# A change to a kernel

A Trainium2 kernel in raw Bass. Each change is traced through the code before it is run; then its result is given, and at the end why.

## The inputs

From the reference program:

~~~python
D_MODEL = 1024
BATCH = 1
SEQ = 256
DEPTH = 2
HEAD_DIM = 128
MOBA_HEADS = 4
RET_HEADS = 4
MOBA_BLOCK = 256
MOBA_TOPK = 3
MOBA_QCHUNK = 32
RET_CHUNK = 128
CONV_WIDTH = 3
PEER_HEADS = 8
PEER_NKEYS = 128
PEER_NEXPERTS = PEER_NKEYS * PEER_NKEYS
PEER_TOPK = 16
PEER_DKEY = 256
PEER_TOKCHUNK = 128
ROPE_THETA = 10000.0
EPS = 1e-6
N_EVEN = (DEPTH + 1) // 2
N_ODD = DEPTH // 2
MOBA_W = MOBA_HEADS * HEAD_DIM
RET_W = RET_HEADS * HEAD_DIM
EVEN_SPLITS = (MOBA_W, MOBA_W, MOBA_W, RET_W, RET_W, RET_W, RET_W)
EVEN_IN = sum(EVEN_SPLITS)
EVEN_OUT_IN = MOBA_W + RET_W
DEPTH_2 = 1
N_META = 16
BLOCK = 128
PAD_FRONT = BLOCK - N_META
HEAD_DIM_2 = 64
FOX_HEADS = 8
SWA_Q_HEADS = 8
SWA_KV_HEADS = 2
WINDOW = 128
N_BUCKETS = 32
MAX_DISTANCE = 128
D_FF = 2816
NEG = -1e30
FORGET_BIAS_INIT = 2.0
FOX_W = FOX_HEADS * HEAD_DIM_2
SWA_QW = SWA_Q_HEADS * HEAD_DIM_2
SWA_KVW = SWA_KV_HEADS * HEAD_DIM_2
D_IN = 3 * FOX_W + FOX_HEADS + SWA_QW + 2 * SWA_KVW + 2 * D_MODEL
def setup_inputs(seed=0):
    out = dict(first_inputs(seed))
    for name, value in second_inputs(seed + 1).items():
        if name != "x":
            out[name + "_2"] = value
    return out
def setup_inputs(seed=0):
    import zlib
    import numpy as np
    out = dict(_drawn_inputs(seed))
    spreads = {}
    factors = {'norm_ffn': 4.555,
     'forget_bias_2': 38.912,
     'fox_q_norm_2': 3.734,
     'fox_k_norm_2': 4.102,
     'swa_q_norm_2': 5.887,
     'swa_k_norm_2': 5.759,
     'swa_sinks_2': 8.0}
    for name, (base, spread) in spreads.items():
        noise = np.random.default_rng([zlib.crc32(name.encode()), seed]).standard_normal(out[name].shape)
        drawn = base * np.exp(spread * noise) if base else spread * noise
        out[name] = __import__('jax').numpy.asarray(drawn.astype(out[name].dtype))
    for name, factor in factors.items():
        out[name] = (out[name] * factor).astype(out[name].dtype)
    return out
~~~

## The kernel

This version passes the check below. Parts that the changes do not touch are left out, as marked.

~~~python
from contextlib import ExitStack
import numpy as np
import concourse.bass as bass
from concourse import mybir
ALU = mybir.AluOpType
ACT = mybir.ActivationFunctionType
AX = mybir.AxisListType
F32 = mybir.dt.float32
F32R = mybir.dt.float32r
F16 = mybir.dt.float16
U32 = mybir.dt.uint32
P = 128
D = 1024
K = D // P
S = 256
META = 16
TA = META + S
XS = slice(META, TA)
ALL = slice(0, TA)
NT = S // P
EPS = 1e-6
NEG = -1e30
HEADS = 4
RING = 4
AHEAD = 2
HELD = 40
HALF = 64
NKEYS = 128
# ... lines 29 to 32 left out
CHUNKS = NKEYS
FF = 2816
FC = FF // P
# ... lines 36 to 41 left out
EVEN_ITEMS = [("proj", 0)]
# ... lines 43 to 55 left out
MOBA_ITEMS = attention_items(HEADS * NT)
RET_ITEMS = [("inner", 0), ("inner", 1), ("outer", 0), ("inner", 2), ("outer", 1), ("gate", 0), ("inner", 3), ("outer", 2), ("gate", 1), ("outer", 3)]
RET_ITEMS += [("mean", j) for j in range(HEADS)] + [("gate", 2), ("gate", 3)]
ODD_ITEMS = [(kind, c) for c in range(K) for kind in ("cgate", "value", "bgate")]
FFN_ITEMS = [(kind, c) for c in range(FC) for kind in ("ffgate", "ffup")]
# ... lines 61 to 73 left out
BRANCH_ITEMS = [(kind, c) for c in range(K) for kind in ("foxout", "swaout")]
SEGMENTS = [("up", None, 0, 24), ("upcoef", None, 24, 16), ("pair", 0, 40, 40), ("pair", 40, 80, 8),
# ... lines 76 to 81 stand in the diff
    if _j == 5:
        QUERY_ITEMS.append(("rstd", 0))
# ... lines 84 to 87 left out
SLOTS_OF = {"up": 1, "upcoef": 1, "pair": 2, "down": 1}
STAGES = [("norm0", 1), ("even", len(EVEN_ITEMS)), ("ret", len(RET_ITEMS)), ("moba", len(MOBA_ITEMS)),
# ... lines 90 to 102 stand in the diff
W0 = {}
_n = 0
for _name, _count in STAGES:
    W0[_name] = _n
# ... lines 107 to 109 left out
    def linear(name, items, kinds, array, first=0):
        base[name] = len(slots)
        n = first
        for i, (kind, j) in enumerate(items):
# ... lines 114 to 131 left out
        for x, (kind, e, h, steps) in enumerate(SEGMENTS):
# ... lines 133 to 152 left out
SLOTS, SLOT0 = plan_slots()
# ... lines 154 to 169 left out
        self.sem, self.n = sem, 0
    def up(self):
        self.n += 1
        return 1
def build(nc, a):
    with ExitStack() as ctx:
        def sb(name, shape, dt=F32):
            return ctx.enter_context(nc.sbuf_tensor(name, shape, dt))
        def sem(name):
            return ctx.enter_context(nc.semaphore(name))
        stream = sb("stream", [P, K, TA])
        normed_parts = [sb(f"normed_{x}", [P, K * TA + P - META], F32R) for x in ("hi", "lo")]
        normed_hi, normed_lo = [x[:, 0:K * TA].rearrange("p (k t) -> p k t", k=K) for x in normed_parts]
        ring = sb("ring", [P, RING, D])
        ring_hi = sb("ring_hi", [P, RING, D], F32R)
# ... lines 185 to 190 stand in the diff
        sub_keys = desk[:, 0:16 * NKEYS].rearrange("p (h e) -> p h e", e=NKEYS)
        rows = desk[:, :].bitcast(F16).rearrange("p (b e t) -> p b e t", b=3, t=4)
        last = product[:, :, :].rearrange("p b t -> p (b t)").bitcast(F16).rearrange("p (e t) -> p e t", t=4)
        hot_second = [rows[:, b, 0:P, :] for b in range(3)] + [rstd[:, 0:2 * P].bitcast(F16).rearrange("p (e t) -> p e t", t=4)]
        hot_first = [rows[:, b, P:P + HALF, :] for b in range(3)] + [last[:, 0:HALF, :]]
        hot_gated = [x.rearrange("p (x e) t -> p x e t", x=2) for x in [rows[:, b, P + HALF:P + 3 * HALF, :] for b in range(3)] + [last[:, HALF:3 * HALF, :]]]
        with nc.sbuf_tensor("gate_b", [P, K, S], F32) as gate_b:
            pass
# ... lines 199 to 204 stand in the diff
        keys4 = sb("keys4", [P, NKEYS, 4], F16)
        small = sb("small", [P, 16])
        ranks = sb("ranks", [P, TOPK, 4], F16)
        with nc.sbuf_tensor("arena", [P, ARENA], F32) as arena:
            pass
        arena_parts = sb("arena_parts", [P, ARENA], F32R)
        acc = ctx.enter_context(nc.psum_tensor("acc", [P, 4, 512], F32))
        work = ctx.enter_context(nc.psum_tensor("work", [P, 4, 512], F32))
        def cst(name, rows=P):
            lo, hi = CONST[name]
            return const[0:rows, lo:hi]
# ... lines 216 to 222 stand in the diff
            at = used.get(group, 0)
            used[group] = at + n
            assert used[group] <= ARENA, group
            v = arena[:, at:at + n]
            names = "abcd"[:len(shape)]
            if len(shape) > 1:
                v = v.rearrange(f"p ({' '.join(names)}) -> p {' '.join(names)}",
                                **{x: s for x, s in zip(names[1:], shape[1:])})
            return v
# ... lines 232 to 246 left out
        cg = view("odd", [2, S])
        u_pad = view("odd", [2, S + 2])
        y_tmp = view("odd", [2, 2, S])
        used["peer"] = HELD * S
        query = view("peer", [16, S])
# ... lines 252 to 268 left out
        coef = arena[:, HELD * S:].rearrange("p (t e) -> p t e", e=HALF)
# ... lines 270 to 275 stand in the diff
        qk2ms = view("mix", [3, TA])
        bias2 = view("mix", [NT, FOXH, TA])
# ... lines 278 to 295 left out
        x_in, early_in, meta_in = sem("x_in"), sem("early_in"), sem("meta_in")
# ... lines 297 to 299 left out
        bank_free = [sem(f"bank_free{b}") for b in range(4)]
        chunk_ready, chunk_used = sem("chunk_ready"), sem("chunk_used")
        hi_ready, lo_ready = sem("hi_ready"), sem("lo_ready")
        squares_ready, plain_ready, lead_ready = sem("squares_ready"), sem("plain_ready"), sem("lead_ready")
        square_used, raw_lead, raw_ready = sem("square_used"), sem("raw_lead"), sem("raw_ready")
        coef_read, hots_used = sem("coef_read"), sem("hots_used")
        stream_block = sem("stream_block")
        normed_ready, stream_ready = sem("normed_ready"), sem("stream_ready")
# ... lines 308 to 315 left out
        ff_ready = sem("ff_ready")
        qksq_ready, qkstd_ready, qk2_ready = sem("qksq_ready"), sem("qkstd_ready"), sem("qk2_ready")
# ... lines 318 to 323 stand in the diff
        stored = sem("stored")
        vec = Tally(sem("vec_step"))
        own = Tally(sem("act_step"))
        def done(w):
            return bank_done[w % 4], w // 4 + 1
        def freed(w):
            return bank_free[w % 4], w // 4 + 1
        def plain(n, k, cols):
            return gate_b[:, k, :] if n in (1, 3) else normed[:, k, cols]
# ... lines 333 to 352 left out
        def product3(pe, out, n, k, hi, lo, start, stop, **more):
            m = n % RING
            w_hi, w_lo = ring_hi[:, m, k * P:(k + 1) * P], ring_lo[:, m, k * P:(k + 1) * P]
            pe.matmul(out, w_hi, hi, start=start, stop=False, **more)
            pe.matmul(out, w_hi, lo, start=False, stop=False, **more)
            return pe.matmul(out, w_lo, hi, start=False, stop=stop, **more)
# ... lines 359 to 366 left out
        def _(sp):
# ... lines 368 to 400 left out
            sp.dma_start(a["out"], stream[:, :, XS]).then_inc(stored, 16)
            sp.wait_ge(stored, 16)
        @block.gpsimd
# ... lines 404 to 412 stand in the diff
                    split_lo(pool, n)
            pool.wait_ge(stream_ready, 5)
            pool.memset(table[:, :], NEG).then_inc(memset_done, 1)
# ... lines 416 to 422 stand in the diff
                             (sinks[:, :], a["sinks"].partition_broadcast(P)),
                             (small[0:FOXH, 4:5], a["forget_bias"])]:
                pool.dma_start(dst, src).then_inc(const2_in, 16)
            pool.wait_ge(table_ready, 2)
            pool.dma_start(a["scratch"].rearrange("q h d -> h q d"),
                           table_out[0:FOXH, :].unsqueeze(1).to_broadcast([FOXH, P, DTAB])).then_inc(table_stored, 16)
# ... lines 429 to 435 left out
        def _(pe):
            def norm(n, cols):
                w = W0[f"norm{n}"]
                wait_bank(pe, w)
                width = cols.stop - cols.start
                if n in SUMMED:
                    pe.wait_ge(square_used, (K - 1) * (SUMMED.index(n) + 1))
# ... lines 443 to 449 stand in the diff
                width = cols.stop - cols.start
                wait_bank(pe, w)
                pe.wait_ge(lo_ready, n + 1)
# ... lines 453 to 465 stand in the diff
                            mm.then_inc(bank_done[(w + x) % 4], 1)
# ... lines 467 to 492 left out
            def even():
                w, n = W0["even"], SLOT0["even"]
# ... lines 495 to 501 stand in the diff
                    elif kind == "rot":
                        pe.wait_ge(*freed(W0["even"] + EVEN_ITEMS.index(("proj", j))))
                        wait_bank(pe, w)
                        pe.matmul(work[:, w % 4, 0:S], cst("rot"), qk1raw[:, j % 2, :], start=True, stop=True).then_inc(bank_done[w % 4], 1)
# ... lines 506 to 568 left out
            def peer(l):
                n = SLOT0[f"query{l}"]
                for i, (kind, j) in enumerate(QUERY_ITEMS):
                    w = W0[f"query{l}"] + i
                    if kind == "query":
                        if j == 0:
                            raw_queries(w, n, l)
                        elif j > 1:
                            project(w, n, slice(0, S), raw_hi, raw_lo)
# ... lines 578 to 584 stand in the diff
                    else:
# ... lines 586 to 593 left out
                def up(n, w, i=0, slots=4, step=1, coef_item=None):
                    pe.wait_ge(bank_free[w % 4], i * step + w // 4)
                    pe.wait_ge(lo_ready, i * slots + (n + 1))
                    for k in range(K):
                        mm = product3(pe, work[:, w % 4, 0:S], n, k, normed_hi[:, k, XS], normed_lo[:, k, XS], k == 0, k == K - 1)
                        if coef_item is not None and k == K // 2 - 1:
                            coefficients(*coef_item, i)
                    mm.then_inc(bank_done[w % 4], 1)
# ... lines 602 to 610 stand in the diff
                    for b in range(2):
                        pe.wait_ge(hots_ready, i * 16 + (2 * count + b + 1))
                        for t in range(4):
                            y = 4 * b + t
                            for x in range(2):
                                at = (2 * count + b) % 4
# ... lines 617 to 623 stand in the diff
                        for t in range(NT):
# ... lines 625 to 650 left out
                    if tail:
# ... lines 652 to 664 stand in the diff
            def mix():
                w0, n = W0["mix"], SLOT0["mix"]
                for i, (kind, j) in enumerate(MIX_ITEMS):
# ... lines 668 to 670 left out
                    if kind == "forget":
                        wait_bank(pe, w)
                        for k in range(K):
                            mm = pe.matmul(work[0:FOXH, w % 4, 0:TA], w_forget[:, k, :], normed[:, k, ALL], start=(k == 0), stop=(k == K - 1))
# ... lines 675 to 681 stand in the diff
                    elif kind == "mean":
                        wait_bank(pe, w)
                        pe.wait_ge(qksq_ready, j + 1)
                        pe.matmul(work[:, w % 4, 0:width], cst("inv_half"), qk2sq[:, j % 3, 0:width], start=True, stop=True).then_inc(bank_done[w % 4], 1)
# ... lines 686 to 726 left out
            def attend():
# ... lines 728 to 730 left out
                for i, (kind, u) in enumerate(ATT_ITEMS):
# ... lines 732 to 753 left out
                    else:
# ... lines 755 to 763 left out
                        for b in range(NT + 1):
                            rows, t = min(P, TA - b * P), max(b - 1, 0)
# ... lines 766 to 778 left out
            linear("evenout", lambda k: normed_hi[:, k, XS], lambda k: normed_lo[:, k, XS], S,
# ... lines 780 to 799 stand in the diff
            def split_to(n):
                while ahead[0] < len(SLOTS) and ahead[0] <= n + AHEAD:
                    split_hi(act, ahead[0])
                    ahead[0] += 1
            def norm(n, cols, written, beside=lambda k: None):
                w = W0[f"norm{n}"]
                width = cols.stop - cols.start
                for k in range(K):
                    if n in SUMMED:
                        break
                    act.wait_ge(*written(k))
                    act.activation(normed[:, k, cols], stream[:, k, cols], ACT.Square).then_inc(squares_ready, 1)
                if n == 0:
# ... lines 813 to 824 stand in the diff
            def split_and_square(name, n, cols, widths=1):
# ... lines 826 to 889 left out
            def peer(l):
# ... lines 891 to 893 left out
                def first_queries(k):
                    if k == 0:
                        split_to(n + 1)
                    elif k in (3, 4):
                        empty(w + k - 3, query[:, k - 3, :], work[:, (w + k - 3) % 4, 0:S])
# ... lines 899 to 904 stand in the diff
                    if kind == "query":
# ... lines 906 to 929 left out
                for x, (kind, e, h, steps) in enumerate(SEGMENTS):
# ... lines 931 to 960 left out
                    else:
# ... lines 962 to 967 stand in the diff
                    if kind == "cgate":
                        w = W0["odd"] + i
                        if c >= 2:
                            act.wait_ge(*freed(W0["odd"] + ODD_ITEMS.index(("value", c - 2))))
                        empty(w, cg[:, c % 2, :], work[:, w % 4, 0:S])
            def feed_forward(x, cols):
# ... lines 974 to 983 stand in the diff
                for i, (kind, j) in enumerate(MIX_ITEMS):
# ... lines 985 to 1036 left out
            def attend():
                w0 = W0["att"]
                def beside(u):
                    if u < UNITS:
                        split_to(SLOT0["gates"] + u // 2)
                    if u < 20 and u % 4 == 0 and u:
                        hold_gates(u // 4 - 1)
                def turn_copy(w, u, i):
                    h, t = u // NT, u % NT
                    if h >= 2:
                        act.wait_ge(*done(w0 + ATT_ITEMS.index(("mix", h - 2))))
                    act.wait_ge(*done(w))
                    act.activation(prob2[:, h % 2, 0:t + 1, t, :], work[:, w % 4, 0:(t + 1) * P].rearrange("p (b q) -> p b q", q=P), ACT.Copy)
                    act.activation(prob2[0:META, h % 2, t + 1, t, :], work[0:META, w % 4, (t + 1) * P:(t + 2) * P], ACT.Copy).then_inc(bank_free[w % 4], 1)
                softmax(ATT_ITEMS, w0, "att", scores2, HEADS * NT, lambda u: META + P * (u % NT + 1) + (0 if u < FOXH * NT else 1), turn_copy, beside)
# ... lines 1052 to 1072 stand in the diff
            mix()
            attend()
# ... lines 1075 to 1080 left out
        def _(dve):
            def step():
                dve.wait_ge(vec.sem, vec.n)
            ahead = [0]
            def split_to(n):
                while ahead[0] < len(SLOTS) and ahead[0] <= n + AHEAD:
                    if not any(ahead[0] in r for r in POOL_SLOTS):
                        split_lo(dve, ahead[0])
                    ahead[0] += 1
            def parts(k, cols, src, ready, hi=normed_hi, lo=normed_lo):
# ... lines 1091 to 1109 stand in the diff
            def even():
                n = SLOT0["even"]
# ... lines 1112 to 1196 left out
            def add_square(n, k, cols):
                width = cols.stop - cols.start
                if n in (1, 3):
                    x = K * (n // 2) + k + 1
                    dve.wait_ge(raw_lead, x)
                    dve.scalar_tensor_tensor(raw_lo[:, k, :], stream[:, k, XS], gains[:, n, k:k + 1], raw_hi[:, k, :].bitcast(F32), ALU.mult, ALU.subtract
# ... lines 1203 to 1209 stand in the diff
            def residual(name, n, cols, scale=1.0, slots=1, squares=None):
                width = cols.stop - cols.start
                for c in range(K):
                    w = W0[name] + c
                    split_to(SLOT0[name] + (c + 1) * slots - 1)
                    dve.wait_ge(*done(w))
# ... lines 1216 to 1242 left out
            def choose(l):
# ... lines 1244 to 1255 left out
                for t in range(NT):
# ... lines 1257 to 1308 left out
                    dve.tensor_reduce(psum8[:, t, 0, :], gate, AX.X, ALU.add).then_inc(vec.sem, vec.up())
                    step()
                    dve.reciprocal(psum8[:, t, 0, :], psum8[:, t, 0, :]).then_inc(vec.sem, vec.up())
                    step()
# ... lines 1313 to 1320 stand in the diff
                    dve.wait_ge(*freed(W0[f"turn{l}"] + t))
                dve.tensor_copy(picks[:, 2, :], gate_rest).then_inc(vec.sem, vec.up())
                step()
                dve.tensor_tensor(picks[:, 3, :], gate_rest, picks[:, 2, :], ALU.subtract).then_inc(vec.sem, vec.up())
                step()
                c0 = l * CHUNKS
                def one_hots(count, tok, h0, w, i, pace=3):
                    for b in range(2):
# ... lines 1329 to 1335 left out
                        first, second = hot_first[at], hot_second[at]
# ... lines 1337 to 1355 left out
                for x, (kind, e, h, steps) in enumerate(SEGMENTS):
# ... lines 1357 to 1390 left out
                    if kind == "upcoef":
# ... lines 1392 to 1403 stand in the diff
                for i, (kind, c) in enumerate(ODD_ITEMS):
                    w = W0["odd"] + i
                    split_to(SLOT0["odd"] + i)
# ... lines 1407 to 1412 stand in the diff
                        dve.tensor_tensor(u_pad[:, b, 2:S + 2], work[:, w % 4, 0:S], cg[:, b, :], ALU.mult).then_inc(bank_free[w % 4], 1)
                        step()
                        dve.wait_ge(*freed(w))
                        dve.tensor_scalar(y_tmp[:, b, 0, :], u_pad[:, b, 0:S], conv[:, 0, c:c + 1], None, ALU.mult).then_inc(vec.sem, vec.up())
                        step()
                        dve.scalar_tensor_tensor(y_tmp[:, b, 1, :], u_pad[:, b, 1:S + 1], conv[:, 1, c:c + 1], y_tmp[:, b, 0, :], ALU.mult, ALU.add).then_inc(vec.sem, vec.up())
# ... lines 1419 to 1424 stand in the diff
                        dve.wait_ge(*freed(w))
                        parts(c, slice(0, S), y_tmp[:, b, 1, :], zy_ready, z2_hi, z2_lo)
            def feed_forward(x, cols):
# ... lines 1428 to 1435 stand in the diff
                        dve.wait_ge(*freed(w))
                        parts(c, cols, ff_hid[:, c % 2, 0:width], ff_ready, ff_hi, ff_lo)
# ... lines 1438 to 1492 left out
            def branch():
                for c in range(K):
# ... lines 1495 to 1498 left out
                    for x in range(2):
                        dve.wait_ge(*done(w + x))
                        dve.tensor_tensor(mix_t[:, b, x, :], work[:, (w + x) % 4, 0:S], gate2[x][:, c, :], ALU.mult).then_inc(bank_free[(w + x) % 4], 1)
                    for x in range(2):
                        dve.wait_ge(*freed(w + x))
                    dve.tensor_tensor(mix_y[:, b, :], mix_t[:, b, 0, :], mix_t[:, b, 1, :], ALU.add).then_inc(vec.sem, vec.up())
# ... lines 1505 to 1510 stand in the diff
                dve.memset(x[:, K * TA:].bitcast(F32), 0.0)
            split_to(-1)
# ... lines 1513 to 1516 left out
            retention()
# ... lines 1518 to 1530 stand in the diff
            mix()
# ... lines 1532 to 1537 left out
def fixed_arrays():
# ... lines 1539 to 1541 left out
    half = P // 2
# ... lines 1543 to 1557 left out
    cols = np.arange(TA)
# ... lines 1559 to 1582 left out
    gains = [x["norm_mix"][0], x["norm_ffn"][0], x["norm_mix"][1], x["norm_ffn"][1], x["final_norm"],
             x["ffn1_norm_2"][0], x["mix_norm_2"][0], x["ffn2_norm_2"][0]]
# ... lines 1585 to 1630 left out
~~~

## The check

Each version is built for the chip and then run in the instruction-level simulator with its race detector on. The run must end, and the outputs must be finite and agree with the reference within bounds. A version can fail by a data race, a semaphore race, a deadlock, NaN or inf, wrong values, a read of memory that it has not written, or a refusal by the build. The simulator fills memory that was never written with NaN and refuses most reads of bytes that still belong to an earlier tile. The race detector takes semaphore waits and drains, with what follows from them, as order. Queue order serves between TensorE's matmuls and transposes, except in the row-tile case below; on another engine it does not order a compute instruction's write after an earlier compute instruction's read, whatever the distance. It also counts as data races, when nothing orders them, two engines on one PSUM bank and 32-partition quadrant, reads included; two matmuls from different row tiles of one tiling mode into one bank and quadrant; and two Pool instructions in which different Q7 cores both read or both write the same 16 partitions, the cores being counted from each operand's start partition. A wait on an engine's compute instruction covers its earlier compute instructions. Most reads of SBUF or PSUM bytes last written under another tensor's name are refused, padding included.

## Change 1, to the kernel above

~~~diff
--- before.py
+++ after.py
@@ -76,6 +76,7 @@
             ("down", 48, None, 16), ("upcoef", None, 88, 16), ("pair", 64, 104, 16), ("pair", 80, 120, 8),
             ("down", 88, None, 32), ("down", 120, None, 8)]
 SUMMED = [1, 3, 6, 7]
+NORMS = [0, 1, 3, 6, 7]
 QUERY_ITEMS = []
 for _j in range(16):
     QUERY_ITEMS.append(("query", _j))
@@ -90,13 +91,13 @@
           ("evenout", K)]
 for _l in range(2):
     if _l == 1:
-        STAGES += [("norm2", 1), ("odd", len(ODD_ITEMS)), ("oddout", K)]
+        STAGES += [("odd", len(ODD_ITEMS)), ("oddout", K)]
     STAGES += [(f"norm{2 * _l + 1}", 1), (f"query{_l}", len(QUERY_ITEMS))]
     for _x, (_kind, _e, _h, _steps) in enumerate(SEGMENTS):
         if _x == 1:
             STAGES += [(f"turn{_l}", 2)]
         STAGES += [(f"expert{_l}.{_x}", _steps * ITEMS_OF[_kind])]
-STAGES += [("norm4", 1), ("norm5", 1), ("ffn1", len(FFN_ITEMS)), ("ffn1out", K),
+STAGES += [("ffn1", len(FFN_ITEMS)), ("ffn1out", K),
            ("norm6", 1), ("mix", len(MIX_ITEMS)), ("att", len(ATT_ITEMS)),
            ("branch", len(BRANCH_ITEMS)), ("mixout", K),
            ("norm7", 1), ("ffn2", len(FFN_ITEMS)), ("ffn2out", K)]
@@ -185,6 +186,7 @@
         ring_lo = sb("ring_lo", [P, RING, D], F32R)
         const = sb("const", [P, N_CONST])
         rstd = sb("rstd", [P, TA])
+        lead_gain = sb("lead_gain", [P, 2, K])
         desk = sb("desk", [P, 3 * 2 * (P + 4 * HALF)])
         normed = desk[:, 0:K * TA].rearrange("p (k t) -> p k t", k=K)
         product = sb("product", [P, 2, S])
@@ -199,6 +201,8 @@
         weighed = sb("weighed", [P, 2, 4, S], F32R)
         square_sum = gate_b.rearrange("p k t -> p (k t)")[:, 0:TA]
         square = gate_b.rearrange("p k t -> p (k t)")[:, TA:3 * TA].rearrange("p (b t) -> p b t", b=2)
+        by_token = desk[:, 0:NT * D].rearrange("p (t d) -> p t d", t=NT)
+        spare = gate_b.rearrange("p k t -> p (k t)")[:, 3 * TA:3 * TA + S]
         gate2 = [desk[:, 0:K * S].rearrange("p (k t) -> p k t", k=K), gate_b]
         picks = sb("picks", [P, 4, S], F16)
         gate_rest = rstd[:, 0:S]
@@ -216,7 +220,8 @@
         ident, iota = cst("ident"), cst("iota")
         gains = cst("gains").rearrange("p (n k) -> p n k", k=K)
         conv = cst("conv").rearrange("p (w k) -> p w k", k=K)
-        eps_col, eps64_col = small[:, 0:1], small[:, 1:2]
+        eps_col, eps64_col, eps2_col = small[:, 0:1], small[:, 1:2], small[:, 5:6]
+        gain45, root4 = lead_gain[:, 0, :], lead_gain[:, 1, :]
         used = {}
         def view(group, shape, arena=arena):
             n = int(np.prod(shape))
@@ -270,6 +275,10 @@
         ff_hi, ff_lo = [view("ffn", [FC, TA], arena_parts) for _ in range(2)]
         ff_hid = view("ffn", [2, TA])
         ff_silu = view("ffn", [2, TA])
+        ff_gate = view("ffn", [2, TA])
+        used["lead"] = 16384
+        squares = view("lead", [K, TA])
+        squares4 = view("lead", [K, S])
         qk2 = view("mix", [QK2, TA])
         qk2raw = view("mix", [3, TA])
         qk2sq = view("mix", [3, TA])
@@ -318,6 +327,10 @@
         forget_in, forget_out, forget_ready = sem("forget_in"), sem("forget_out"), sem("forget_ready")
         table_ready, table_stored, bias_in = sem("table_ready"), sem("table_stored"), sem("bias_in")
         branch_ready = sem("branch_ready")
+        first_turned, second_turned, back_done = sem("first_turned"), sem("second_turned"), sem("back_done")
+        gains_ready, lead_hi, lead_lo, lead_square = sem("gains_ready"), sem("lead_hi"), sem("lead_lo"), sem("lead_square")
+        sum_ready, sum_done, root_ready, silu_ready = sem("sum_ready"), sem("sum_done"), sem("root_ready"), sem("silu_ready")
+        meta_scaled, square4_ready = sem("meta_scaled"), sem("square4_ready")
         gate_done, gate_free = sem("gate_done"), sem("gate_free")
         gate_ready, forget_hi, forget_lo = sem("gate_ready"), sem("forget_hi"), sem("forget_lo")
         memset_done = sem("memset_done")
@@ -404,9 +417,13 @@
         def _(pool):
             pool.memset(eps_col, EPS).then_inc(memset_done, 1)
             pool.memset(eps64_col, HD2 * EPS).then_inc(memset_done, 1)
+            pool.memset(eps2_col, EPS * EPS).then_inc(memset_done, 1)
             for x, slots in enumerate(POOL_SLOTS):
                 if x % 3 == 0:
-                    pool.wait_ge(normed_ready, K * (2 * (x // 3) + 1))
+                    if x == 0:
+                        pool.wait_ge(normed_ready, K)
+                    else:
+                        pool.wait_ge(lead_lo, K)
                     pool.dma_start(desk[:, 0:16 * NKEYS], a[f"subkey{x // 3}"]).then_inc(keys_in, 16)
                 pool.wait_ge(lo_ready, slots[0])
                 for n in slots:
@@ -416,7 +433,7 @@
             pool.memset(forget[:, :, :], 0.0).then_inc(memset_done, 1)
             for b in range(2):
                 pool.memset(prob2[:, b, 1, 0, :], 0.0).then_inc(memset_done, 1)
-            pool.wait_ge(memset_done, 6)
+            pool.wait_ge(memset_done, 7)
             for dst, src in [(mask2[:, :, :], a["foxmask"]), (w_forget[:, :, :], a["w_forget"]),
                              (neg_head[0:FOXH, :, :], a["neg_head"]),
                              (table[0:NB, :], a["table"]), (onehot[0:NB + 1, :], a["onehot"]),
@@ -443,7 +460,7 @@
                     pe.matmul(work[:, w % 4, 0:width], cst("inv_d"), square_sum[:, 0:width], start=True, stop=True).then_inc(bank_done[w % 4], 1)
                     return
                 for k in range(K):
-                    pe.wait_ge(squares_ready, K * n + k + 1)
+                    pe.wait_ge(squares_ready, K * NORMS.index(n) + k + 1)
                     mm = pe.matmul(work[:, w % 4, 0:width], cst("inv_d"), normed[:, k, cols], start=(k == 0), stop=(k == K - 1))
                 mm.then_inc(bank_done[w % 4], 1)
             def project(w, n, cols, hi=normed_hi, lo=normed_lo):
@@ -453,13 +470,13 @@
                 for k in range(K):
                     mm = product3(pe, work[:, w % 4, 0:width], n, k, hi[:, k, cols], lo[:, k, cols], k == 0, k == K - 1)
                 mm.then_inc(bank_done[w % 4], 1)
-            def project_two(w, n, cols, norm):
+            def project_two(w, n, cols, ready, count):
                 width = cols.stop - cols.start
                 wait_bank(pe, w)
                 wait_bank(pe, w + 1)
                 pe.wait_ge(lo_ready, n + 2)
                 for k in range(K):
-                    pe.wait_ge(normed_ready, K * norm + k + 1)
+                    pe.wait_ge(ready, count + k + 1)
                     for x in range(2):
                         mm = product3(pe, work[:, (w + x) % 4, 0:width], n + x, k, normed_hi[:, k, cols], normed_lo[:, k, cols], k == 0, k == K - 1)
                         if k == K - 1:
@@ -495,7 +512,7 @@
                 for kind, j in EVEN_ITEMS:
                     if kind == "proj":
                         if j == 0:
-                            project_two(w, n, XS, 0)
+                            project_two(w, n, XS, normed_ready, 0)
                         elif j > 1:
                             project(w, n, XS)
                         n += 1
@@ -578,7 +595,7 @@
                         n += 1
                     elif kind == "rstd":
                         wait_bank(pe, w)
-                        pe.wait_ge(plain_ready, K * (2 * l + 1) + 1)
+                        pe.wait_ge(plain_ready, K * (l + 1) + 1)
                         for t in range(NT):
                             mm = pe.transpose(work[:, w % 4, t * P:(t + 1) * P], rstd[:, t * P:(t + 1) * P], ident)
                         mm.then_inc(bank_done[w % 4], 1)
@@ -602,9 +619,13 @@
                 def down(n, e, i=0, slots=4):
                     pe.wait_ge(chunk_ready, i * 4 + (l * CHUNKS + e + 1))
                     pe.wait_ge(lo_ready, i * slots + (n + 1))
-                    for k in range(K):
-                        mm = product3(pe, acc[:, k // 2, (k % 2) * S:(k % 2 + 1) * S], n, k, weighed[:, 0, e % 4, :], weighed[:, 1, e % 4, :],
-                                      e == 0 and k % 2 == 0, e == CHUNKS - 1, skip_group_check=True)
+                    m = n % RING
+                    for t in range(NT):
+                        by_hi, by_lo = [weighed[:, x, e % 4, t * P:(t + 1) * P] for x in range(2)]
+                        for x, (tokens, rows) in enumerate(((by_hi, ring_hi), (by_hi, ring_lo), (by_lo, ring_hi))):
+                            for half in range(2):
+                                mm = pe.matmul(acc[:, 2 * half + t, :], tokens, rows[:, m, half * 512:(half + 1) * 512],
+                                               start=(e == 0 and x == 0), stop=(e == CHUNKS - 1 and x == 2), skip_group_check=True)
                     mm.then_inc(chunk_used, 1)
                 def coefficients(w, count, i=0, step=3):
                     pe.wait_ge(bank_free[w % 4], i * step + w // 4)
@@ -617,7 +638,7 @@
                                 mm = pe.matmul(work[:, w % 4, y * HALF:(y + 1) * HALF], hot_second[at][:, :, t], hot_gated[at][:, x, :, t], start=(x == 0), stop=(x == 1))
                         mm.then_inc(*((hots_read, 1) if b == 0 else (bank_done[w % 4], 1)))
                 built = l * 2 * S // 8
-                pe.wait_ge(normed_ready, K * (2 * l + 2))
+                pe.wait_ge(normed_ready, K * (l + 2))
                 for x, (kind, e, h, steps) in enumerate(SEGMENTS):
                     w0, base, per, step = W0[f"expert{l}.{x}"], SLOT0[f"expert{l}.{x}"], 4 * SLOTS_OF[kind], ITEMS_OF[kind]
                     def turn_picks():
@@ -652,13 +673,28 @@
                         four(steps - tail, 0)
                     if kind == "upcoef":
                         built += S // 8
+                for c in range(K):
+                    pe.wait_ge(first_turned, 2 * l + c // 4 + 1)
+                    pe.wait_ge(second_turned, 2 * l + c // 4 + 1)
+                    for t in range(NT):
+                        mm = pe.transpose(acc[:, c // 2, (c % 2) * S + t * P:(c % 2) * S + (t + 1) * P], by_token[:, t, c * P:(c + 1) * P], ident)
+                    mm.then_inc(back_done, 1)
+            def mean_square(bank, width, count):
+                pe.wait_ge(sum_ready, count)
+                pe.matmul(acc[:, bank, 0:width], cst("inv_d"), square_sum[:, 0:width], start=True, stop=True).then_inc(sum_done, 1)
             def odd():
-                project_two(W0["odd"], SLOT0["odd"], XS, 2)
+                project_two(W0["odd"], SLOT0["odd"], XS, lead_lo, 0)
                 for i in range(2, len(ODD_ITEMS)):
+                    if i == 3:
+                        mean_square(0, S, 1)
                     project(W0["odd"] + i, SLOT0["odd"] + i, XS)
-            def feed_forward(x, n_norm, cols):
-                project_two(W0[f"ffn{x}"], SLOT0[f"ffn{x}"], cols, n_norm - 1)
+            def feed_forward(x, cols):
+                project_two(W0[f"ffn{x}"], SLOT0[f"ffn{x}"], cols, *((lead_lo, K) if x == 1 else (normed_ready, 4 * K)))
                 for i in range(2, len(FFN_ITEMS)):
+                    if x == 1 and i == 3:
+                        mean_square(0, TA, 2)
+                    if x == 1 and i == 24:
+                        mean_square(1, S, 3)
                     project(W0[f"ffn{x}"] + i, SLOT0[f"ffn{x}"] + i, cols)
                 linear(f"ffn{x}out", lambda k: ff_hi[:, k, cols], lambda k: ff_lo[:, k, cols], cols.stop - cols.start,
                        lambda k: (ff_ready, FC * (x - 1) + k + 1), FC)
@@ -675,7 +711,7 @@
                         mm.then_inc(bank_done[w % 4], 1)
                     elif kind == "proj":
                         if j == 0:
-                            project_two(w, n, cols, 5)
+                            project_two(w, n, cols, normed_ready, 3 * K)
                         elif j > 1:
                             project(w, n, cols)
                         n += 1
@@ -780,20 +816,17 @@
                    lambda k: freed(W0["moba"] + MOBA_ITEMS.index(("mix", k))) if k < HEADS else (mixed_ready, k - HEADS + 1),
                    first=[0, 4, 1, 5, 2, 6, 3, 7])
             peer(0)
-            norm(2, XS)
             odd()
             linear("oddout", lambda k: z2_hi[:, k, :], lambda k: z2_lo[:, k, :], S, lambda k: (zy_ready, k + 1))
             peer(1)
-            norm(4, XS)
-            norm(5, ALL)
-            feed_forward(1, 5, ALL)
+            feed_forward(1, ALL)
             norm(6, ALL)
             mix()
             attend()
             branch()
             linear("mixout", lambda k: normed_hi[:, k, XS], lambda k: normed_lo[:, k, XS], S, lambda k: (branch_ready, k + 1))
             norm(7, XS)
-            feed_forward(2, 7, XS)
+            feed_forward(2, XS)
         @block.scalar
         def _(act):
             ahead = [0]
@@ -813,12 +846,14 @@
                     split_to(-1)
                 act.wait_ge(*done(w))
                 act.activation(rstd[:, 0:width], work[:, w % 4, 0:width], ACT.Sqrt, bias=eps_col).then_inc(bank_free[w % 4], 1)
-                if n != 4:
-                    for k in range(K):
-                        x = K * (n - (n > 4)) + k + 1
-                        act.wait_ge(plain_ready, x)
-                        act.activation(normed_hi[:, k, cols], plain(n, k, cols), ACT.Copy).then_inc(lead_ready, 1)
-                        beside(k)
+                if n == 0:
+                    act.wait_ge(gains_ready, 1)
+                    act.activation(root4, root4, ACT.Sqrt, bias=eps_col).then_inc(own.sem, own.up())
+                    act.wait_ge(own.sem, own.n)
+                for k in range(K):
+                    act.wait_ge(plain_ready, K * NORMS.index(n) + k + 1)
+                    act.activation(normed_hi[:, k, cols], plain(n, k, cols), ACT.Copy).then_inc(lead_ready, 1)
+                    beside(k)
             def split_all(name, widths=1):
                 for c in range(K):
                     split_to(SLOT0[name] + (c + 1) * widths - 1)
@@ -899,6 +934,9 @@
                     elif k == 6:
                         split_to(n + 2)
                 norm(2 * l + 1, XS, None, first_queries)
+                if l:
+                    act.wait_ge(meta_scaled, 1)
+                    act.activation(normed_hi[:, :, 0:META], product[:, 0, 0:K * META].rearrange("p (k t) -> p k t", k=K), ACT.Copy).then_inc(meta_scaled, 1)
                 n += 2
                 for i, (kind, j) in enumerate(QUERY_ITEMS):
                     w = W0[f"query{l}"] + i
@@ -962,6 +1000,27 @@
                         with act.Fori(0, steps // 4 - 1) as i:
                             four(4, i)
                 ahead[0] = SLOT0[f"expert{l}.{len(SEGMENTS) - 1}"] + SEGMENTS[-1][3] + AHEAD
+                act.wait_ge(chunk_used, (l + 1) * CHUNKS)
+                for half in range(2):
+                    act.activation(by_token[:, 0, half * 512:(half + 1) * 512], acc[:, 2 * half, :], ACT.Copy).then_inc(first_turned, 1)
+                lead_norm(l)
+            def lead_norm(l):
+                n, cols = (SLOT0["odd"], XS) if l == 0 else (SLOT0["ffn1"], ALL)
+                for k in range(K):
+                    gain = gains[:, 2, k:k + 1] if l == 0 else gain45[:, k:k + 1]
+                    act.wait_ge(stream_block, l * K + k + 1)
+                    act.activation(normed_hi[:, k, XS], stream[:, k, XS], ACT.Copy, scale=gain).then_inc(lead_hi, 1)
+                    act.activation(squares[:, k, XS], stream[:, k, XS], ACT.Square, scale=1.0 if l == 0 else root4[:, k:k + 1]).then_inc(lead_square, 1)
+                    if k == 4:
+                        split_to(n)
+                if l:
+                    act.activation(squares[:, :, 0:META], stream[:, :, 0:META], ACT.Square).then_inc(lead_square, 1)
+                split_to(n + 1)
+                act.wait_ge(sum_done, l + 1)
+                if l:
+                    act.activation(rstd[:, 0:META], acc[:, 0, 0:META], ACT.Sqrt, bias=eps_col)
+                act.activation(rstd[:, cols.stop - cols.start - S:cols.stop - cols.start], acc[:, 0, cols.stop - cols.start - S:cols.stop - cols.start], ACT.Sqrt,
+                               bias=eps_col if l == 0 else eps2_col).then_inc(root_ready, 1)
             def odd():
                 for i, (kind, c) in enumerate(ODD_ITEMS):
                     split_to(SLOT0["odd"] + i)
@@ -974,10 +1033,19 @@
                 width = cols.stop - cols.start
                 for i, (kind, c) in enumerate(FFN_ITEMS):
                     split_to(SLOT0[f"ffn{x}"] + i)
+                    if kind == "ffup" and x == 1 and c < K:
+                        act.activation(squares4[:, c, :], stream[:, c, XS], ACT.Square).then_inc(square4_ready, 1)
+                    if kind == "ffup" and x == 1 and c == 12:
+                        act.wait_ge(sum_done, 3)
+                        act.activation(spare, acc[:, 1, 0:S], ACT.Sqrt, bias=eps_col).then_inc(root_ready, 1)
                     if kind == "ffgate":
                         w = W0[f"ffn{x}"] + i
                         if c >= 2:
                             act.wait_ge(ff_ready, FC * (x - 1) + c - 1)
+                        if x == 1:
+                            act.wait_ge(*freed(w))
+                            act.activation(ff_silu[:, c % 2, :], ff_gate[:, c % 2, :], ACT.Silu).then_inc(silu_ready, 1)
+                            continue
                         empty(w, ff_silu[:, c % 2, 0:width], work[:, w % 4, 0:width], ACT.Silu)
             def mix():
                 w0, n = W0["mix"], SLOT0["mix"]
@@ -1052,21 +1120,16 @@
                 for b in range(4):
                     for x in range(2):
                         finish_gates(b, x)
-            act.wait_ge(memset_done, 2)
-            after = lambda name: lambda k: freed(W0[name] + k)
+            act.wait_ge(memset_done, 3)
             norm(0, XS, lambda k: (x_in, 16))
             even()
             retention()
             moba()
             split_and_square("evenout", 1, XS)
             peer(0)
-            norm(2, XS, lambda k: (stream_block, k + 1))
             odd()
             split_and_square("oddout", 3, XS)
             peer(1)
-            norm(4, XS, lambda k: (stream_block, K + k + 1))
-            act.wait_ge(meta_in, 16)
-            norm(5, ALL, lambda k: (stream_block, 2 * K + k + 1))
             feed_forward(1, ALL)
             split_and_square("ffn1out", 6, ALL, 3)
             norm(6, ALL, None)
@@ -1091,19 +1154,19 @@
                 dve.tensor_copy(hi[:, k, cols], src).then_inc(vec.sem, vec.up())
                 step()
                 dve.tensor_tensor(lo[:, k, cols], src, hi[:, k, cols].bitcast(F32), ALU.subtract).then_inc(ready, 1)
-            def norm(n, cols, dst=None, beside=lambda k: None):
+            def norm(n, cols, beside=lambda k: None):
                 w = W0[f"norm{n}"]
                 width = cols.stop - cols.start
                 dve.wait_ge(*freed(w))
                 dve.reciprocal(rstd[:, 0:width], rstd[:, 0:width]).then_inc(vec.sem, vec.up())
                 step()
-                first = K * (n - (n > 4))
+                first = K * NORMS.index(n)
                 for k in range(K + 1):
                     beside(k)
                     if k < K:
-                        dve.scalar_tensor_tensor(dst[:, k, cols] if dst is not None else plain(n, k, cols), stream[:, k, cols], gains[:, n, k:k + 1], rstd[:, 0:width], ALU.mult, ALU.mult
-                                                 ).then_inc(stream_block if n == 4 else plain_ready, 1)
-                    if k and n != 4:
+                        dve.scalar_tensor_tensor(plain(n, k, cols), stream[:, k, cols], gains[:, n, k:k + 1], rstd[:, 0:width], ALU.mult, ALU.mult
+                                                 ).then_inc(plain_ready, 1)
+                    if k:
                         dve.wait_ge(lead_ready, first + k)
                         dve.tensor_tensor(normed_lo[:, k - 1, cols], plain(n, k - 1, cols), normed_hi[:, k - 1, cols].bitcast(F32), ALU.subtract
                                           ).then_inc(normed_ready, 1)
@@ -1203,7 +1266,7 @@
                                              ).then_inc(raw_ready, 1)
                 if k:
                     s = (K - 1) * SUMMED.index(n) + k - 1
-                    dve.wait_ge(squares_ready, K * n + k + 1)
+                    dve.wait_ge(squares_ready, K * NORMS.index(n) + k + 1)
                     if k > 1:
                         dve.wait_ge(square_used, s)
                     dve.tensor_tensor(square_sum[:, 0:width], square_sum[:, 0:width], square[:, k % 2, 0:width], ALU.add).then_inc(square_used, 1)
@@ -1313,8 +1376,14 @@
                     dve.tensor_tensor(gate, gate, psum8[:, t, 0, :].unsqueeze(2).to_broadcast([P, PH, TOPK]), ALU.mult).then_inc(picks_ready, 1)
             def peer(l):
                 split_to(SLOT0[f"query{l}"])
-                norm(2 * l + 1, XS, None, lambda k: k == 3 and split_to(SLOT0[f"query{l}"] + 1))
+                norm(2 * l + 1, XS, lambda k: k == 3 and split_to(SLOT0[f"query{l}"] + 1))
                 split_to(SLOT0[f"query{l}"] + 2)
+                if l:
+                    dve.wait_ge(meta_in, 16)
+                    scaled = product[:, 0, 0:K * META].rearrange("p (k t) -> p k t", k=K)
+                    dve.tensor_tensor(scaled, stream[:, :, 0:META], gains[:, 5, :].unsqueeze(2).to_broadcast([P, K, META]), ALU.mult).then_inc(meta_scaled, 1)
+                    dve.wait_ge(meta_scaled, 2)
+                    dve.tensor_tensor(normed_lo[:, :, 0:META], scaled, normed_hi[:, :, 0:META].bitcast(F32), ALU.subtract).then_inc(vec.sem, vec.up())
                 choose(l)
                 split_lo(dve, SLOT0[f"expert{l}.1"])
                 for t in range(NT):
@@ -1392,12 +1461,33 @@
                         built += S // 8
                 ahead[0] = SLOT0[f"expert{l}.{len(SEGMENTS) - 1}"] + SEGMENTS[-1][3] + AHEAD
                 dve.wait_ge(chunk_used, c0 + CHUNKS)
-                for k in range(K):
-                    dve.tensor_tensor(stream[:, k, XS], stream[:, k, XS], acc[:, k // 2, (k % 2) * S:(k % 2 + 1) * S], ALU.add).then_inc(stream_block, 1)
+                for half in range(2):
+                    dve.tensor_copy(by_token[:, 1, half * 512:(half + 1) * 512], acc[:, 2 * half + 1, :]).then_inc(second_turned, 1)
+                lead_norm(l)
+            def lead_norm(l):
+                n, width = (SLOT0["odd"], S) if l == 0 else (SLOT0["ffn1"], TA)
+                for k in range(K + 1):
+                    if k < K:
+                        dve.wait_ge(back_done, l * K + 2 * (k // 2) + 2)
+                        dve.tensor_tensor(stream[:, k, XS], stream[:, k, XS], acc[:, k // 2, (k % 2) * S:(k % 2 + 1) * S], ALU.add).then_inc(stream_block, 1)
+                    if k:
+                        gain = gains[:, 2, k - 1:k] if l == 0 else gain45[:, k - 1:k]
+                        dve.wait_ge(lead_hi, l * K + k)
+                        dve.scalar_tensor_tensor(normed_lo[:, k - 1, XS], stream[:, k - 1, XS], gain, normed_hi[:, k - 1, XS].bitcast(F32), ALU.mult, ALU.subtract
+                                                 ).then_inc(lead_lo, 1)
                 dve.wait_ge(stream_block, K * (l + 1))
                 dve.engine_nop().then_inc(stream_ready, 1)
+                split_to(n)
+                dve.wait_ge(lead_square, K + l * (K + 1))
+                dve.tensor_reduce(square_sum[:, 0:width], squares[:, :, TA - width:TA].rearrange("p k t -> p t k"), AX.X, ALU.add).then_inc(sum_ready, 1)
+                split_to(n + 1)
+                dve.wait_ge(root_ready, l + 1)
+                dve.reciprocal(rstd[:, 0:width], rstd[:, 0:width]).then_inc(vec.sem, vec.up())
+                step()
+                if l == 0:
+                    dve.tensor_tensor(spare, rstd[:, 0:S], rstd[:, 0:S], ALU.mult).then_inc(vec.sem, vec.up())
+                    step()
             def odd():
-                split_to(SLOT0["odd"])
                 for b in range(2):
                     ins = dve.memset(u_pad[:, b, 0:2], 0.0)
                 ins.then_inc(vec.sem, vec.up())
@@ -1407,6 +1497,8 @@
                     b = c % 2
                     if kind == "value":
                         dve.wait_ge(*freed(w - 1))
+                        dve.tensor_tensor(cg[:, b, :], cg[:, b, :], spare, ALU.mult).then_inc(vec.sem, vec.up())
+                        step()
                         dve.wait_ge(*done(w))
                         if c >= 2:
                             dve.wait_ge(zy_ready, c - 1)
@@ -1419,6 +1511,8 @@
                         step()
                         dve.scalar_tensor_tensor(y_tmp[:, b, 0, :], u_pad[:, b, 2:S + 2], conv[:, 2, c:c + 1], y_tmp[:, b, 1, :], ALU.mult, ALU.add).then_inc(vec.sem, vec.up())
                         step()
+                        dve.tensor_tensor(y_tmp[:, b, 0, :], y_tmp[:, b, 0, :], rstd[:, 0:S], ALU.mult).then_inc(vec.sem, vec.up())
+                        step()
                     elif kind == "bgate":
                         dve.wait_ge(*done(w))
                         dve.tensor_tensor(y_tmp[:, b, 1, :], work[:, w % 4, 0:S], y_tmp[:, b, 0, :], ALU.mult).then_inc(bank_free[w % 4], 1)
@@ -1428,8 +1522,29 @@
                 width = cols.stop - cols.start
                 for i, (kind, c) in enumerate(FFN_ITEMS):
                     split_to(SLOT0[f"ffn{x}"] + i)
-                    if kind == "ffup":
-                        w = W0[f"ffn{x}"] + i
+                    w = W0[f"ffn{x}"] + i
+                    if kind == "ffgate" and x == 1:
+                        dve.wait_ge(*done(w))
+                        dve.tensor_tensor(ff_gate[:, c % 2, :], work[:, w % 4, 0:width], rstd[:, 0:width], ALU.mult).then_inc(bank_free[w % 4], 1)
+                        if c == 9:
+                            dve.wait_ge(square4_ready, K)
+                            dve.tensor_reduce(square_sum[:, 0:S], squares4[:, :, :].rearrange("p k t -> p t k"), AX.X, ALU.add).then_inc(sum_ready, 1)
+                        elif c == 13:
+                            dve.wait_ge(root_ready, 3)
+                            dve.reciprocal(spare, spare).then_inc(vec.sem, vec.up())
+                            step()
+                        elif c > 13:
+                            k = c - 14
+                            dve.scalar_tensor_tensor(stream[:, k, XS], stream[:, k, XS], gains[:, 4, k:k + 1], spare, ALU.mult, ALU.mult).then_inc(vec.sem, vec.up())
+                    elif kind == "ffup" and x == 1:
+                        dve.wait_ge(*done(w))
+                        dve.tensor_tensor(ff_hid[:, c % 2, :], work[:, w % 4, 0:width], rstd[:, 0:width], ALU.mult).then_inc(bank_free[w % 4], 1)
+                        dve.wait_ge(*freed(w))
+                        dve.wait_ge(silu_ready, c + 1)
+                        dve.tensor_tensor(ff_hid[:, c % 2, :], ff_hid[:, c % 2, :], ff_silu[:, c % 2, :], ALU.mult).then_inc(vec.sem, vec.up())
+                        step()
+                        parts(c, cols, ff_hid[:, c % 2, :], ff_ready, ff_hi, ff_lo)
+                    elif kind == "ffup":
                         dve.wait_ge(*freed(w - 1))
                         dve.wait_ge(*done(w))
                         dve.tensor_tensor(ff_hid[:, c % 2, 0:width], work[:, w % 4, 0:width], ff_silu[:, c % 2, 0:width], ALU.mult).then_inc(bank_free[w % 4], 1)
@@ -1505,6 +1620,8 @@
                     step()
                     parts(c, XS, mix_y[:, b, :], branch_ready)
             dve.wait_ge(const_in, 16)
+            dve.tensor_tensor(root4, gains[:, 4, :], gains[:, 4, :], ALU.mult).then_inc(gains_ready, 1)
+            dve.tensor_tensor(gain45, gains[:, 4, :], gains[:, 5, :], ALU.mult).then_inc(vec.sem, vec.up())
             dve.tensor_copy(keys4[:, :, :], iota.unsqueeze(2).to_broadcast([P, NKEYS, 4]))
             dve.tensor_copy(ranks[:, :, :], iota[:, 0:TOPK].unsqueeze(2).to_broadcast([P, TOPK, 4]))
             for x in normed_parts:
@@ -1518,13 +1635,9 @@
             moba()
             residual("evenout", 1, XS, squares=1)
             peer(0)
-            norm(2, XS)
             odd()
             residual("oddout", 3, XS, squares=3)
             peer(1)
-            norm(4, XS, stream)
-            dve.wait_ge(meta_in, 16)
-            norm(5, ALL)
             feed_forward(1, ALL)
             residual("ffn1out", 5, ALL, 0.5, 3, squares=6)
             norm(6, ALL)
~~~

### Trace

1. Hunks in order.
 - Stages norm2, norm4 and norm5 go; `NORMS` appears.
 - New `lead_gain` and `by_token` (desk, 0:2048); `spare` is gate_b 816:1072; `eps2_col` is small column 5.
 - New views: `ff_gate`, and `squares`, `squares4` at arena 16384.
 - Twelve new semaphores. Pool gains a memset (6→7) and waits on `lead_lo`.
 - PE: `squares_ready`, `plain_ready` and `normed_ready` are renumbered. `down` is transposed into acc as [token, 512 d], followed by transposes back. `mean_square` uses acc banks 0 and 1.
 - ACT and DVE: `lead_norm`, meta columns through `product`, late rstd in `odd` and `ffn1`, late stream scaling.

2. Are the renumbered counts right? NORMS indexes 0,1,3,6,7 as 0..4. `plain_ready` K*(l+1)+1 gives 9 and 17, the first blocks of norms 1 and 3. `normed_ready` K*(l+2) gives 16 and 24, mix starts at 24 and ffn2 at 32. The norms that incremented `squares_ready` for 2, 4 and 5 are gone with their waits. `memset_done`: 3 constants + table + forget + 2 prob2 = 7. Waits in omitted lines cannot be checked. Printed ones agree.

3. `down`: is the product the same? The old form took ring rows as stationary and weighed as moving. The new lhsT is `weighed[:, x, e % 4, t*P:(t+1)*P]` and rhs is `rows[:, m, half*512...]`, so out is [128 tokens, 512], one bank each: 2*half+t = 0,1,2,3. The pairs are hi·hi, hi·lo, lo·hi. Start is at e=0, x=0 once per bank; a write covers the whole bank, so no group clears another. Stop is at e=127, x=2. The single `chunk_used` sits on the last matmul; matmuls complete in order. Closes.

4. Turning back. ACT waits `chunk_used` 128(l+1), copies banks 0 and 2 to by_token row 0; DVE copies banks 1 and 3 to row 1. PE for c=0..3 waits both counts 2l+1 and writes banks 0,1; for c=4..7 it waits 2l+2 and writes banks 2,3. Could PE write bank 0 while ACT reads it? `first_turned` 1 closes that; ACT is then only on bank 2. DVE's add for k waits `back_done` l*8+2*(k//2)+2: k=0 waits 2, so bank 0 is complete while PE is on bank 1; k=7 waits 8. Columns c*128 of by_token lie in half c//4. No collision.

5. Desk bytes. Hots in desk were read by PE before the last `chunk_used`. The subkey1 DMA overwrites by_token; Pool waits `lead_lo` K, which DVE reaches after `back_done` 8, so all transposes are over. For x=0 it waits `normed_ready` K, as before. Closed by `pool.wait_ge(lead_lo, K)`.

6. `lead_norm(0)`. DVE writes stream k and increments `stream_block`; ACT waits k+1, writes normed_hi with gain 2, increments `lead_hi`; DVE waits k and subtracts from the same product. PE waits `lead_lo` k+1, which covers both parts. PE's old reads of normed_hi ended before `chunk_used`. ACT reads gains and gain45 without a const wait of its own; `stream_block` follows DVE's const wait and gain45 write. Root4: DVE writes, `gains_ready` 1, ACT takes the square root in place and waits on `own`.

7. Squares at arena 16384:18560 overlap coef. Is a coef reader alive? Coefs were consumed before their weighed chunks, hence before `chunk_used` and `stream_block`. `lead_square` reaches 8, then 8+8+1 = 17 = K+(K+1). At l=0 columns 16:272 are reduced, exactly those written. `square_sum` and `spare` reuse weighed's bytes but are written as gate_b before being read as gate_b; PE's weighed reads are done.

8. Deadlock in `odd`? PE does items 0,1,2, then `mean_square(0, S, 1)` before item 3. Item 2 needs `lo_ready` n+3; DVE's `split_to(n)` covers slot n+2 before the reduction, and ACT's `split_to(n)` precedes its `sum_done` wait. `split_to(n + 1)` reaches slot n+3, whose ring place held the finished slot n-1. `root_ready` then frees DVE. No cycle. For ffn1 the same order holds with sum 2.

9. Algebra in `odd`: cg is multiplied by spare = r², then by the value: both factors carry r per token before the convolution; y is then multiplied by r for bgate. Cg is rewritten by ACT only after `freed` of value c-2, which follows the multiply. Correct.

10. Norms 4 and 5 fused: x·g4·g5/sqrt(mean(x²g4²) + eps·(mean(x²)+eps)). `root4 = sqrt(g4² + eps)` and bias eps² give exactly that. Meta columns keep gain 5 and eps_col. rstd 0:16 is filled from acc 0:16 and 16:272 from the rest; both precede `root_ready` 2.

11. Meta path in peer(1). DVE waits `meta_in`, writes product 0:128 (last used in peer 0, ordered by `chunk_used`). ACT waits 1, its own increment makes 2, DVE waits 2. ACT's wait of 1 can be met only by DVE's increment. ACT's later read of stream meta follows through `meta_scaled`. PE meanwhile reads only XS columns. When SP issues the meta load is in omitted, unchanged lines.

12. ffn1 trips. Gate c: DVE scales into ff_gate, increments bank_free; ACT waits `freed(w)` and `ff_ready` c-1, writes silu; up c: DVE writes ff_hid, waits `silu_ready` c+1. Is ff_hid[c%2] overwritten before the read of c-2? The `step()` of trip c-1 waits on a later DVE instruction, which covers that read. ff_gate reuse follows `silu_ready` c-1. c=21 is the same.

13. Late scaling. ACT writes squares4 at c=0..7; DVE reduces at c=9 (item 18); PE takes the sum before item 24; ACT takes the root at item 25; DVE inverts at item 26 (c=13) and scales blocks 0..7 at c=14..21. Each producer precedes its consumer, with no backward wait. The previous `square_sum` was read by PE before `root_ready` 2. acc bank 1 was last read by DVE's adds, before `sum_ready` 3. The residual's stream reads follow the steps of c=21.

14. Build. lead_gain adds 64 bytes; the total cannot be formed because N_CONST and ARENA are left out. coef's S*64 floats after 10240 imply an arena of 26624, so views ending at 20608 fit. Scale as a [P,1] pointer on an ACTIVATE is stated in the Trainium skill on ScalarE activation tables; a per-partition scale on Copy specifically is a small open risk.

15. Weighing. No fault stands. The riskiest new access is PE's transpose into acc banks that ACT and DVE have just read, closed by `pe.wait_ge(first_turned, 2 * l + c // 4 + 1)` and its twin. Residual doubt lies in omitted waits and Copy's pointer scale. The forecast is that it passes.

Verdict before the run: it passes the check (chance of passing: 79 in 100).

### Result

The version passed the check. It also gave the right result on a Trainium2 chip.

## Why change 1 passed

A near version failed with a data race:

~~~text
PsumBankConflict: PSUM bank conflict (core 0): DVE READ(acc) and the earlier PE WRITE(acc) both use PSUM bank 0, partitions 0-31, and nothing orders them: the earlier instruction is PE instruction #7005 and engine DVE is only synchronized with PE instructions through #7003.
Prior Instruction I-5716 :  PE Matmult out=[dt.float32@acc_set+384:[[2048, 128], [1, 128]]] in=[dt.float32@const_set:[[1126, 128], [1, 128]], dt.float32@desk_set+1152:[[2304, 128], [1, 128]]] start_tensor_calc=True stop_tensor_calc=True is_transpose=True tile_size=(128, 128) tile_position=(0, 0)  update:S[back_done]++1
[cut]
~~~

From that version to this one:

~~~diff
--- before.py
+++ after.py
@@ -1469,5 +1469,5 @@
                 for k in range(K + 1):
                     if k < K:
-                        dve.wait_ge(back_done, l * K + k + 1)
+                        dve.wait_ge(back_done, l * K + 2 * (k // 2) + 2)
                         dve.tensor_tensor(stream[:, k, XS], stream[:, k, XS], acc[:, k // 2, (k % 2) * S:(k % 2 + 1) * S], ALU.add).then_inc(stream_block, 1)
                     if k:
~~~

After the change, PE transposes the expert sum back into `acc`, and DVE adds it to `stream` while PE is still transposing. Two blocks share a bank, since `acc[:, c // 2, (c % 2) * S + ...]` puts c=0 and c=1 both in bank 0. The count that lets DVE read must therefore cover the pair, not the block.

`dve.wait_ge(back_done, l * K + 2 * (k // 2) + 2)` does this. For l=0, k=0 and k=1 wait for 2, k=2 and k=3 for 4, and k=7 for 8.

The near version waited for `l * K + k + 1`, so k=0 needed only 1. The named PE write is at `acc_set+384` from `desk_set+1152`: column 256+128 and by_token 1024+128, that is c=1, t=1. DVE was ordered only through #7003, likely the last transpose of c=0, while #7005 still wrote bank 0. The DVE read is likely the k=0 add, whose columns 0:256 are disjoint from that write.

The rule that two engines on one bank and 32-partition quadrant conflict, whatever the columns, is in the message and in the Trainium skill on PSUM. In the other direction, the waits on `first_turned` and `second_turned` keep PE out of a bank pair until ACT and DVE have copied it. No run removes those.

The trace in hindsight. The forecast was right. Step 4 decided it: it worked out the `back_done` wait as 2 for k=0 and 8 for k=7, and placed PE on bank 1 by then. Step 15 ranked the `first_turned` side of the same exchange as riskiest; the near run broke the `back_done` side.

Step 1 is false in "Twelve new semaphores": the hunk declares 3 + 4 + 4 + 2 = 13.

Step 14 rested on a guess: "imply an arena of 26624" assumes that coef has S rows, while `ARENA` is left out. The pass settles that the views fit and that Copy takes a per-partition scale. Steps 2 and 11 left waits and the meta load in omitted lines; the pass found no fault there.

To carry over. When one engine drains PSUM while PE still writes it block by block, check that each wait covers every block in the bank being read, not just the block whose columns are read.
